# A change to a kernel

A Trainium2 kernel in raw Bass. Each change is traced through the code before it is run; then its result is given, and at the end why.

## The inputs

From the reference program:

~~~python
D_MODEL = 1024
BATCH = 1
SEQ = 512
DEPTH = 1
HEAD_DIM = 64
NA_HEADS = 8
NB_HEADS = 8
NB_KV_HEADS = 2
GRID_W = 64
NA_KH_MAX = 8
NA_KW = 16
WIN = 128
BLOCK = 128
ROPE_THETA = 10000.0
D_FF = 2816
EPS = 1e-6
WIDTH_A = NA_HEADS * HEAD_DIM
WIDTH_BQ = NB_HEADS * HEAD_DIM
WIDTH_BKV = NB_KV_HEADS * HEAD_DIM
D_IN = 3 * WIDTH_A + WIDTH_BQ + 2 * WIDTH_BKV + 2 * D_MODEL
SPLITS = (WIDTH_A, 2 * WIDTH_A, 3 * WIDTH_A,
          3 * WIDTH_A + WIDTH_BQ,
          3 * WIDTH_A + WIDTH_BQ + WIDTH_BKV,
          3 * WIDTH_A + WIDTH_BQ + 2 * WIDTH_BKV,
          3 * WIDTH_A + WIDTH_BQ + 2 * WIDTH_BKV + D_MODEL)
DEPTH_2 = 2
N_MIXERS = 2
CONV_K = 4
M_INNER = 2 * D_MODEL
M_HEADS = 4
M_DV = M_INNER // M_HEADS
M_DK = M_DV // 2
M_CHUNK = 64
R_WIDTH = 3 * D_MODEL // 2
R_BLOCKS = 8
R_BS = R_WIDTH // R_BLOCKS
LRU_C = 8.0
N_A = (DEPTH_2 + 1) // 2
N_B = DEPTH_2 // 2
_drawn_inputs = setup_inputs
def setup_inputs(seed=0):
    out = dict(first_inputs(seed))
    for name, value in second_inputs(seed + 1).items():
        if name != "x":
            out[name + "_2"] = value
    return out
def setup_inputs(seed=0):
    import zlib
    import numpy as np
    out = dict(_drawn_inputs(seed))
    spreads = {}
    factors = {'ffn1_norm': 3.975,
     'mix_norm': 8.0,
     'na_rpb': 5.038,
     'sink_logit': 8.0,
     'ffn2_norm': 4.755,
     'm_conv_b_2': 3.162,
     'm_b_i_2': 64.0,
     'm_skip_2': 3.59,
     'r_b_a_2': 55.734,
     'r_b_x_2': 29.102,
     'm_norm_w_2': 3.101}
    for name, (base, spread) in spreads.items():
        noise = np.random.default_rng([zlib.crc32(name.encode()), seed]).standard_normal(out[name].shape)
        drawn = base * np.exp(spread * noise) if base else spread * noise
        out[name] = __import__('jax').numpy.asarray(drawn.astype(out[name].dtype))
    for name, factor in factors.items():
        out[name] = (out[name] * factor).astype(out[name].dtype)
    return out
~~~

## The kernel

This version passes the check below. Parts that the changes do not touch are left out, as marked.

~~~python
from contextlib import ExitStack, contextmanager
import concourse.bass as bass
from concourse import mybir
F32 = mybir.dt.float32
F32R = mybir.dt.float32r
ACT = mybir.ActivationFunctionType
ALU = mybir.AluOpType
AX_X = mybir.AxisListType.X
P = 128
T = 512
D = 1024
DC = D // P
UB = 8
F_CHUNKS = 22
HD = 64
SCALE = HD ** -0.5
# ... lines 17 to 21 left out
RG_CHUNKS = 12
KEY_COL0 = (0, 8, 24, 32)
# ... lines 24 to 36 stand in the diff
U_HEAD0 = U_GATES + 1
U_PAIR0 = U_HEAD0 + M_HEADS * U_HEAD
U_ROUT = U_PAIR0 + 4 * U_PAIR
U_END = U_ROUT + 2 * DC
U_ALL = U_END + 3
G_FFN = 2 * F_CHUNKS + DC
# ... lines 43 to 48 stand in the diff
G_HEAD0 = G_GATES + 1
G_HEAD = 24
# ... lines 51 to 56 left out
V_SINK = 56
# ... lines 58 to 62 left out
V_ALL = V_PAIR + 4 * V_PER_PAIR
GATE_BLOCKS = [(0, 0), (1, 0), (0, 1), (1, 1), (2, 1), (1, 2), (2, 2)]
class Lin:
    def __init__(self, c, m=0, i=None):
        self.c, self.m, self.i = c, m, i
    def __add__(self, k):
        return Lin(self.c + k, self.m, self.i)
    def v(self, scale=1):
        return self.c * scale if self.i is None else self.i * (self.m * scale) + self.c * scale
    def half(self):
        return Lin(self.c // 2, self.m // 2, self.i)
    @property
    def slot(self):
        assert self.m % 2 == 0
        return self.c % 2
def of_head(i):
    return (lambda c, m: Lin(c, m, i)) if i is not None else (lambda c, m: Lin(c + m * (M_HEADS - 1)))
class Steps:
    def __init__(self, engine, sem):
        self.engine, self.sem, self.at = engine, sem, Lin(0)
    def __call__(self, ins):
        ins.then_inc(self.sem, 1)
        self.at = self.at + 1
    def wait(self):
        self.engine.wait_ge(self.sem, self.at.v())
# ... lines 88 to 94 left out
def build_program(nc, x_in, w_in, vec_in, bias_in, rope_in, maskb_in, ident_in, sel_in, causal_in, out):
    ctx = ExitStack()
    with ctx:
        def sb(name, shape, dt=F32, scope=ctx):
            return scope.enter_context(nc.sbuf_tensor(name, shape, dt))
        def sem(name):
            return ctx.enter_context(nc.semaphore(name))
        x = sb("x", [P, DC, T])
        rstd = sb("rstd", [P, T])
# ... lines 104 to 106 left out
        w_raw = sb("w_raw", [P, 2, UB * P])
        w_hi = sb("w_hi", [P, 2, UB * P], F32R)
        w_lo = sb("w_lo", [P, 2, UB * P], F32R)
        u_hi = sb("u_hi", [P, DC, T], F32R)
        u_lo = sb("u_lo", [P, DC, T], F32R)
        vecs = sb("vecs", [P, V_ALL])
        ones = sb("ones", [P, P])
        ident = sb("ident", [P, P])
        eps = sb("eps", [P, 1])
        with ExitStack() as s:
# ... lines 117 to 122 left out
        with ExitStack() as s:
            ya_hi = sb("ya_hi", [P, 4, T], F32R, s)
# ... lines 125 to 154 stand in the diff
            a_col = sb("a_col", [P, 4, 4], F32, s)
            a_head = sb("a_head", [P, 4], F32, s)
# ... lines 157 to 162 left out
            with ExitStack() as s2:
                g_rows = [sb(f"g_row{k}", [4, T], F32, s2) for k in range(10)]
# ... lines 165 to 173 left out
            pre = sb("pre", [P, 2, T], F32, s)
# ... lines 175 to 178 left out
        with ExitStack() as s:
# ... lines 180 to 189 left out
            decay = sb("decay", [P, 3, T], F32, s)
            tanh = sb("tanh", [P, 3, T], F32, s)
# ... lines 192 to 198 stand in the diff
        tab_loaded = sem("tab_loaded")
        ident_loaded = sem("ident_loaded")
# ... lines 201 to 204 left out
        hi_ready = sem("hi_ready")
        lo_ready = sem("lo_ready")
        unit_used = sem("unit_used")
        bank_read = sem("bank_read")
# ... lines 209 to 223 left out
        v_moved = sem("v_moved")
        cos_ready = sem("cos_ready")
        rotated = sem("rotated")
        bias_loaded = [sem("bias_loaded0"), sem("bias_loaded1")]
        scored = sem("scored")
        biased = sem("biased")
        row_max_ready = sem("row_max_ready")
        exp_ready = sem("exp_ready")
        prob_ready = sem("prob_ready")
        transposed = sem("transposed")
        prob_t_ready = sem("prob_t_ready")
        attended = sem("attended")
        att_hi_ready = sem("att_hi_ready")
        att_lo_ready = sem("att_lo_ready")
        sig_ready = sem("sig_ready")
        merged_ready = sem("merged_ready")
        merged_hi_ready = sem("merged_hi_ready")
        merged_lo_ready = sem("merged_lo_ready")
# ... lines 242 to 289 left out
        out_ready = sem("out_ready")
        stored = sem("stored")
# ... lines 292 to 305 stand in the diff
                sp.dma_start(w_raw[:, k, :], w_in[k]).then_inc(raw_loaded[k], 16)
            with sp.Fori(1, U_ALL // 2) as i:
                for k in range(2):
                    sp.wait_ge(lo_ready, i * 2 + (k - 1))
                    sp.dma_start(w_raw[:, k, :], w_in[bass.ds(i * 2 + k, 1)].rearrange("a p c -> (a p) c"))\
# ... lines 311 to 316 left out
        def _(pe):
            def product(o, pairs, n, last_of_unit=False, start=True, stop=True):
                ins = None
                for k, (b, hi, lo) in enumerate(pairs):
                    wh = w_hi[:, n.slot, b * P:(b + 1) * P]
                    wl = w_lo[:, n.slot, b * P:(b + 1) * P]
                    nc.tensor.matmul(o, wh, hi, start=start and k == 0, stop=False)
                    nc.tensor.matmul(o, wh, lo, start=False, stop=False)
                    ins = nc.tensor.matmul(o, wl, hi, start=False, stop=stop and k == len(pairs) - 1)
                if last_of_unit:
                    ins.then_inc(unit_used, 1)
                return ins
            def unit_ready(n):
                pe.wait_ge(lo_ready, (n + 1).v())
            def bank_free(g):
                pe.wait_ge(bank_read, (g + 1).v())
# ... lines 333 to 348 left out
            def ffn(f, q, nu, u0, g0):
# ... lines 350 to 357 left out
                with pe.Fori(0, DC // 2) as i:
                    for e in range(2):
                        n, g = Lin(u0 + 2 * F_CHUNKS + 3 * e, 6, i), Lin(g0 + 2 * F_CHUNKS + e, 2, i)
                        bank_free(g)
                        for part in range(3):
                            unit_ready(n + part)
                            ks = range(8 * part, min(8 * part + 8, F_CHUNKS))
# ... lines 365 to 374 left out
            for t in range(4):
                ins = nc.tensor.matmul(stat[:, t:t + 1], rstd[0:1, t * P:(t + 1) * P], ones[0:1, 0:1], start=True, stop=True)
            ins.then_inc(rcol_ready, 1)
            for part in range(4):
                n = Lin(U_MIX + 8 + part)
                unit_ready(n)
                for t in range(4):
                    tok = slice(t * P, (t + 1) * P)
                    for c in range(2):
# ... lines 384 to 387 left out
                        ins = nc.tensor.matmul(bank[3 + t][:, :], u_hi[:, k, tok], wl, start=False, stop=k == 7)
                ins.then_inc(unit_used, 1)
# ... lines 390 to 393 left out
            bank_free(g)
            for t in range(4):
                tok = slice(t * P, (t + 1) * P)
                for k in range(8):
                    wh, wl = w_hi[:, n.slot, k * P:(k + 1) * P], w_lo[:, n.slot, k * P:(k + 1) * P]
                    o = bank[g.slot][:, tok]
                    nc.tensor.matmul(o, u_hi[:, k, tok], wh, start=k == 0, stop=False)
                    nc.tensor.matmul(o, u_lo[:, k, tok], wh, start=False, stop=False)
                    ins = nc.tensor.matmul(o, u_hi[:, k, tok], wl, start=False, stop=k == 7)
            ins.then_inc(unit_used, 1)
            pe.wait_ge(bank_read, G_MIX + 14 + 2)
# ... lines 405 to 470 stand in the diff
            norm_stat(4)
            h0, gh0 = Lin(U_HEAD0), Lin(G_HEAD0)
# ... lines 473 to 476 left out
            for t in range(4):
                ins = nc.tensor.matmul(bank[3][:, 4 * t:4 * t + 4], g_rows[5][:, t * P:(t + 1) * P], ident[0:4, 0:4],
                                       start=True, stop=True)
            ins.then_inc(gates_pe, 1)
# ... lines 481 to 491 left out
            def head(i):
# ... lines 493 to 506 left out
                for si in range(4):
                    if si >= 2:
                        pe.wait_ge(sw_ready, of(si - 1, 4).v())
                    for e in range(2):
                        ins = nc.tensor.matmul(bank[3 + si % 2][:, si * P:T], k_m[:, e, si * P:(si + 1) * P],
                                               q_m[:, e, si * P:T], start=e == 0, stop=e == 1)
                    ins.then_inc(s_ready, 1)
                for part in range(2):
                    n = n0 + 9 + part
                    unit_ready(n)
                    for t in range(4):
                        tok = slice(t * P, (t + 1) * P)
                        for c in range(2):
# ... lines 520 to 524 left out
                            ins = nc.tensor.matmul(o, xm_hi[:, k, tok], wl, start=False, stop=k == 3)
# ... lines 526 to 529 left out
                for si in range(4):
                    ins = nc.tensor.matmul(bank[3][:, si * P:T], ones[:, :], sw[:, si, si * P:T], start=si == 0, stop=si == 3)
                ins.then_inc(den_ready, 1)
                for c in range(4):
                    for si in range(4):
                        ins = nc.tensor.matmul(bank[4 + c][:, si * P:T], v_m[:, si, c * P:(c + 1) * P],
# ... lines 536 to 597 left out
        def _(act):
# ... lines 599 to 604 left out
            def split_raw(n):
                act.wait_ge(raw_loaded[n.slot], (n.half() + 1).v(16))
                if n.i is not None or n.c >= 2:
                    act.wait_ge(unit_used, (n + (-1)).v())
                nc.scalar.activation(w_hi[:, n.slot, :], w_raw[:, n.slot, :], ACT.Copy).then_inc(hi_ready, 1)
            def norm_chunk(q, m, nu, gcol):
                act.wait_ge(sq_added, m.v() + 9 * q if m.i is not None else 9 * q + m.c)
                if nu is not None:
                    col = vecs[:, bass.ds(m.v() + gcol, 1)] if m.i is not None else vecs[:, gcol + m.c:gcol + m.c + 1]
                    nc.scalar.activation(at_chunk(u_hi, m), at_chunk(x, m), ACT.Copy, scale=col).then_inc(u_hi_ready, 1)
                nc.scalar.activation(sq[:, m.slot:m.slot + 1, :], at_chunk(x, m), ACT.Square).then_inc(sq_ready, 1)
            def at_chunk(t, m):
                return t[:, bass.ds(m.v(), 1), :] if m.i is not None else t[:, m.c:m.c + 1, :]
            def norm_rms(q):
                act.wait_ge(stat_ready, q + 1)
                nc.scalar.activation(rms[:, :], stat[:, :], ACT.Sqrt, bias=eps[:, 0:1], scale=1.0 / D).then_inc(rms_ready, 1)
            def ffn(f, q, q_next, nu_next, gcol, u0, g0):
                norm_rms(q)
                act.preload_act_table(ACT.Silu)
                with act.Fori(0, F_CHUNKS) as i:
# ... lines 625 to 630 left out
                    nc.scalar.activation(hid_hi[:, bass.ds(i, 1), :], hid[:, :].unsqueeze(1), ACT.Copy).then_inc(hid_hi_ready, 1)
# ... lines 632 to 647 left out
            with act.Fori(0, 4) as i:
                for e in range(2):
                    split_raw(Lin(U_MIX + 2 + e, 2, i))
            for k in range(4):
                split_raw(Lin(U_MIX + 10 + k))
            act.wait_ge(rcol_copied, 1)
            for t in range(4):
                nc.scalar.activation(v_a[:, t, :], bank[3 + t][:, :], ACT.Copy, scale=rstd_col[:, t:t + 1]).then_inc(va_ready, 1)
            for k in range(5):
                split_raw(Lin(U_MIX + 14 + k))
            split_raw(Lin(U_MIX + 19))
            act.wait_ge(bank_read, G_MIX + 13 + 2)
            vb_bank = bank[Lin(G_MIX + 13).slot]
# ... lines 661 to 708 stand in the diff
                    act.wait_ge(bank_read, Lin(G_WOUT0 + e + 3, 2, i).v())
                    norm_chunk(2, Lin(e, 2, i), 2, V_FFN2)
# ... lines 711 to 716 left out
            split_raw(Lin(U_GATES + 2))
            act.wait_ge(f_abs_ready, 1)
            nc.scalar.activation(g_rows[3][:, :], g_rows[2][:, :], ACT.Exp, scale=-1.0).then_inc(gates_act, 1)
            act.wait_ge(gates_act, 1)
            nc.scalar.activation(g_rows[4][:, :], g_rows[3][:, :], ACT.Ln, bias=1.0).then_inc(gates_act, 1)
            def inner_hi(n, g, c):
                split_raw(n + 2)
                act.wait_ge(bank_read, (g + 3).v())
                nc.scalar.activation(xm_hi[:, c, :], xm[:, c, 3:T + 3], ACT.Copy).then_inc(xm_hi_ready, 1)
# ... lines 726 to 733 left out
            nc.scalar.activation(g_rows[9][:, :], g_rows[8][:, :], ACT.Exp, scale=-1.0).then_inc(gates_act, 1)
# ... lines 735 to 738 left out
            def head(i):
                of = of_head(i)
                n0, g0 = of(U_HEAD0, U_HEAD), of(G_HEAD0, G_HEAD)
                def gate_act_of(j, n, g):
                    split_raw(n + 2)
                    act.wait_ge(bank_read, (g + 3).v())
                    dst, f = (o_sig, ACT.Sigmoid) if j < 4 else (z_act, ACT.Silu)
                    nc.scalar.activation(dst[:, j % 4, :], pre[:, j % 2, :], f).then_inc(oz_ready, 1)
                act.wait_ge(unit_used, (n0 + 4).v())
                act.wait_ge(xc_ready, of(4, 4).v())
                for c in range(4):
                    nc.scalar.activation(xy_hi[:, c, :], xc[:, c, :], ACT.Copy).then_inc(xc_hi_ready, 1)
                gate_act_of(0, n0 + 4, g0 + 4)
                gate_act_of(1, n0 + 5, g0 + 5)
                for si in range(4):
                    act.wait_ge(w_arg, of(si + 1, 4).v())
                    nc.scalar.activation(sw[:, si, si * P:T], sw[:, si, si * P:T], ACT.Exp).then_inc(w_exp, 1)
# ... lines 756 to 855 left out
        def _(dve):
# ... lines 857 to 863 left out
            def at_chunk(t, m):
                return t[:, bass.ds(m.v(), 1), :] if m.i is not None else t[:, m.c:m.c + 1, :]
            def split_lo(n):
                dve.wait_ge(hi_ready, (n + 1).v())
                nc.vector.tensor_tensor(w_lo[:, n.slot, :], w_raw[:, n.slot, :], w_hi[:, n.slot, :].bitcast(F32), ALU.subtract)\
                  .then_inc(lo_ready, 1)
            def lo_part(dst, src, hi):
                return nc.vector.tensor_tensor(dst, src, hi.bitcast(F32), ALU.subtract)
            def unit_done(n):
                dve.wait_ge(unit_used, (n + 1).v())
# ... lines 874 to 912 left out
            def convolve(dst, src, w, b, c):
                step(nc.vector.tensor_scalar(dst, src[:, c, 0:T], w(0), b, ALU.mult, ALU.add))
                for j in range(1, 4):
                    step.wait()
                    ins = nc.vector.scalar_tensor_tensor(dst, src[:, c, j:j + T], w(j), dst, ALU.mult, ALU.add)
# ... lines 918 to 927 left out
            for m in range(4):
# ... lines 929 to 932 left out
                nc.vector.tensor_tensor(qk_a[:, m, :].rearrange("p (j r c) -> p j r c", j=4, r=8),
                                        bank[g.slot][:, :].rearrange(by_window, j=4, r=8),
                                        rstd[:, :].rearrange(by_window, j=4, r=8), ALU.mult).then_inc(bank_read, 1)
            with dve.Fori(0, 2) as i:
                for e in range(2):
# ... lines 938 to 940 left out
                    nc.vector.tensor_tensor(qk_a[:, bass.ds(i * 2 + e + 4, 1), :], bank[g.slot][:, :].unsqueeze(1),
                                            rstd[:, :].unsqueeze(1), ALU.mult).then_inc(bank_read, 1)
# ... lines 943 to 947 left out
            for k in range(5):
                n, g = Lin(U_MIX + 12 + k), Lin(G_MIX + 8 + k)
                split_lo(n + 2)
                unit_done(n)
                scaled(unrot[:, :], g).then_inc(bank_read, 1)
                dve.wait_ge(bank_read, (g + 3).v())
                for b in range(4):
                    s0, d0 = 32 * b, 32 * (b ^ 1)
                    step(nc.vector.tensor_tensor(rot_sin[d0:d0 + 32, :], unrot[s0:s0 + 32, :], rope[s0:s0 + 32, 1, :], ALU.mult))
                step.wait()
# ... lines 958 to 1030 stand in the diff
                    split_lo(n + 2)
                    unit_done(n)
                    add_to_x(Lin(e, 2, i), g, 1.0)
# ... lines 1034 to 1036 left out
            for m in range(DC):
                nc.vector.scalar_tensor_tensor(x[:, m, :], x[:, m, :], vecs[:, V_FINAL + m:V_FINAL + m + 1], rstd[:, :],
# ... lines 1039 to 1048 left out
            nc.vector.tensor_tensor(f_row[:, :], gb[32:36, :], rstd[32:36, :], ALU.mult).then_inc(bank_read, 1)
            step.wait()
# ... lines 1051 to 1053 left out
            step.wait()
# ... lines 1055 to 1059 left out
            def inner_lo(of, h, c):
                dve.wait_ge(xm_hi_ready, of(4 * h + c + 1, 4).v())
                lo_part(xm_lo[:, c, :], xm[:, c, 3:T + 3], xm_hi[:, c, :]).then_inc(xm_lo_ready, 1)
# ... lines 1063 to 1075 left out
            step.wait()
            step(nc.vector.tensor_tensor_scan(cum_f[:, :], f_abs[:, :], f_log[:, :], 0.0, ALU.mult, ALU.add))
            step.wait()
# ... lines 1079 to 1287 left out
            def rc_lo_part(c, k3):
                dve.wait_ge(rc_hi_ready, (k3 + (c + 1)).v())
                lo_part(rc_lo[:, c, :], rc[:, c, :], rc_hi[:, c, :]).then_inc(rc_lo_ready, 1)
# ... lines 1291 to 1311 left out
        def _(pool):
            step = Steps(pool, pool_step)
            def norm_sum(q):
# ... lines 1315 to 1317 left out
                for m in range(DC):
                    pool.wait_ge(sq_ready, DC * q + m + 1)
                    pool.wait_ge(sq_added, 9 * q + m + 1)
                    nc.gpsimd.tensor_tensor(sumsq[:, :], sumsq[:, :], sq[:, m % 2, :], ALU.add).then_inc(sq_added, 1)
            norm_sum(0)
            norm_sum(1)
# ... lines 1324 to 1331 stand in the diff
                if k > 0:
                    pool.wait_ge(rotated, k)
                nc.gpsimd.tensor_tensor(rot_cos[:, :], unrot[:, :], rope[:, 0, :], ALU.mult).then_inc(cos_ready, 1)
                if k == 0:
                    pool.wait_ge(va_ready, 4)
                if k < 4:
# ... lines 1338 to 1346 stand in the diff
            pool.dma_start(sel[:, :, :], sel_in).then_inc(sel_loaded, 16)
            pool.dma_start(causal[:, :], causal_in).then_inc(causal_loaded, 16)
            norm_sum(4)
            pool.wait_ge(causal_loaded, 16)
            with pool.Fori(0, M_HEADS) as i, step.turns(i, M_HEADS, 2):
# ... lines 1352 to 1356 left out
                step(nc.gpsimd.tensor_tensor(hsum[:, :], hh[:, 0, :], hh[:, 1, :], ALU.add))
                pool.wait_ge(h_ready, Lin(3, 4, i).v())
                step.wait()
                step(nc.gpsimd.tensor_tensor(hsum[:, :], hsum[:, :], hh[:, 2, :], ALU.add))
                pool.wait_ge(h_ready, Lin(4, 4, i).v())
                step.wait()
                nc.gpsimd.tensor_tensor(hsum[:, :], hsum[:, :], hh[:, 3, :], ALU.add).then_inc(h_summed, 1)
# ... lines 1364 to 1391 left out
def weight_stream(a):
    import numpy as np
    units = []
    def columns(w, c, rows=range(8)):
        units.append(blocks(w, [(r, c) for r in rows]))
    def ffn(gate_w, up_w, down_w):
# ... lines 1398 to 1400 left out
        for c in range(DC):
            for part in range(3):
                columns(down_w, c, range(8 * part, min(8 * part + 8, F_CHUNKS)))
    order = np.concatenate([np.arange(HD * h, HD * (h + 1)) for j in range(4) for h in (j, j + 4)])
    ffn(a["ffn1_w_gate"][0], a["ffn1_w_up"][0], a["ffn1_w_down"][0])
    w = a["w_in"][0]
    for c in range(8):
        columns(w, c)
# ... lines 1409 to 1411 left out
    for c in range(4):
        columns(qb, c)
# ... lines 1414 to 1422 stand in the diff
        columns(a["w_out"][0], c)
    ffn(a["ffn2_w_gate"][0], a["ffn2_w_up"][0], a["ffn2_w_down"][0])
# ... lines 1425 to 1428 left out
    columns(gates, 0)
    for c in range(4):
        columns(w, c)
# ... lines 1432 to 1496 left out
    for kind, j in enumerate((0, 1, 3)):
# ... lines 1498 to 1508 left out
    half = HD // 2
# ... lines 1510 to 1512 left out
    rope = np.stack([np.tile(cos, (4, 1)), np.concatenate([sin, -sin, sin, -sin])], axis=1)
# ... lines 1514 to 1519 left out
    return rope.astype(np.float32), mask, np.eye(P, dtype=np.float32), sel, np.where(k >= q, 1, 0).astype(np.float32)
# ... lines 1521 to 1525 left out
    rope, mask, ident, sel, causal = tables()
# ... lines 1527 to 1539 left out
~~~

## The check

Each version is built for the chip and then run in the instruction-level simulator with its race detector on. The run must end, and the outputs must be finite and agree with the reference within bounds. A version can fail by a data race, a semaphore race, a deadlock, NaN or inf, wrong values, a read of memory that it has not written, or a refusal by the build. The simulator fills memory that was never written with NaN and refuses most reads of bytes that still belong to an earlier tile.

## Change 1, to the kernel above

~~~diff
--- before.py
+++ after.py
@@ -24,13 +24,16 @@
 BIAS_OF = (0, 1, 1, 2)
 U_FFN = 2 * F_CHUNKS + 3 * DC
 U_QKV = 18
-U_MERGE = 3 * DC
+U_GATE = 2 * DC
+U_BRANCH = DC
+U_MERGE = U_GATE + U_BRANCH
 U_WOUT = DC
 U_HEAD = 20
 U_PAIR = 8
 U_FFN1 = 0
 U_MIX = U_FFN1 + U_FFN
 U_MERGE0 = U_MIX + U_QKV
+U_BR0 = U_MERGE0 + U_GATE
 U_WOUT0 = U_MERGE0 + U_MERGE
 U_FFN2 = U_WOUT0 + U_WOUT
 U_GATES = U_FFN2 + U_FFN
@@ -43,6 +46,7 @@
 G_FFN1 = 0
 G_MIX = G_FFN1 + G_FFN
 G_MERGE0 = G_MIX + 14
+G_BR0 = G_MERGE0 + U_GATE
 G_WOUT0 = G_MERGE0 + 4 * DC
 G_FFN2 = G_WOUT0 + DC
 G_GATES = G_FFN2 + G_FFN
@@ -125,30 +129,32 @@
             ya_lo = sb("ya_lo", [P, 4, T], F32R, s)
             yb_hi = sb("yb_hi", [P, 4, T], F32R, s)
             yb_lo = sb("yb_lo", [P, 4, T], F32R, s)
+            gate_a = sb("gate_a", [P, DC, T], F32, s)
+            qk_a = sb("qk_a", [P, DC, T], F32, s)
+            gate_b = qk_a
             with ExitStack() as s2:
-                qk_a = sb("qk_a", [P, 8, T], F32, s2)
-                v_a = sb("v_a", [P, 4, T], F32, s2)
                 v_win = sb("v_win", [P, 4, 2, T], F32, s2)
+                bias = sb("bias", [P, 2, 2, 3 * 256], F32, s2)
                 qk_b = sb("qk_b", [P, 5, T], F32, s2)
                 v_b = sb("v_b", [P, 4, P], F32, s2)
-                bias = sb("bias", [P, 2, 3 * 256], F32, s2)
-                rope = sb("rope", [P, 2, T], F32, s2)
                 mask_b = sb("mask_b", [P, 3 * P], F32, s2)
                 rstd_col = sb("rstd_col", [P, 4], F32, s2)
-                unrot = sb("unrot", [P, T], F32, s2)
-                rot_cos = sb("rot_cos", [P, T], F32, s2)
-                rot_sin = sb("rot_sin", [P, T], F32, s2)
-                score = sb("score", [P, 2, 384], F32, s2)
-                prob = sb("prob", [P, 2, 384], F32, s2)
-                prob_t = sb("prob_t", [P, 2, 384], F32, s2)
                 row = sb("row", [P, 2, 8], F32, s2)
+                with ExitStack() as s3:
+                    rope = sb("rope", [P, 2, T], F32, s3)
+                    unrot = sb("unrot", [P, T], F32, s3)
+                    rot_cos = sb("rot_cos", [P, T], F32, s3)
+                    rot_sin = sb("rot_sin", [P, T], F32, s3)
+                    v_a = sb("v_a", [P, 4, T], F32, s3)
+                with ExitStack() as s3:
+                    prob = sb("prob", [P, 2, 2, 385], F32, s3)
+                    rope_rest = sb("rope_rest", [P, 1020], F32, s3)
+                    prob_t = sb("prob_t", [P, 2, 2, 384], F32, s3)
             with ExitStack() as s2:
                 merged_hi = sb("merged_hi", [P, DC, T], F32R, s2)
                 merged_lo = sb("merged_lo", [P, DC, T], F32R, s2)
-                gate_pre = sb("gate_pre", [P, 2, T], F32, s2)
-                gate_sig = sb("gate_sig", [P, 2, T], F32, s2)
                 branch = sb("branch", [P, 2, T], F32, s2)
-                merged = sb("merged", [P, T], F32, s2)
+                merged = sb("merged", [P, 2, T], F32, s2)
         with ExitStack() as s:
             neg_max = sb("neg_max", [P, M_HEADS, T], F32, s)
             floor = sb("floor", [P, M_HEADS, T], F32, s)
@@ -192,7 +198,8 @@
             pvec = sb("pvec", [P, V_PER_PAIR], F32, s)
             rate = sb("rate", [P, 5, RG_CHUNKS], F32, s)
             pair_rate = sb("pair_rate", [P, 2, 3], F32, s)
-        bank = [ctx.enter_context(nc.psum_tensor(f"bank{k}", [P, T], F32)) for k in range(8)]
+        banks = ctx.enter_context(nc.psum_tensor("banks", [P, 8, T], F32))
+        bank = [banks[:, k, :] for k in range(8)]
         stat = bank[2]
         x_loaded = [sem(f"x_loaded{k}") for k in range(4)]
         vec_loaded = sem("vec_loaded")
@@ -292,14 +299,18 @@
         block = ctx.enter_context(nc.Block())
         def grid(ap, c0, n):
             return ap.rearrange("p (r c) -> p r c", r=8)[:, :, c0:c0 + n]
-        A_TILES = [("a", m, j, e) for m in range(4) for j in range(4) for e in range(2)]
-        B_TILES = [("b", m, n, e) for m in range(4) for n in range(4) for e in range(2)]
-        TILES = A_TILES + B_TILES
+        PAIRS = [(kind, m, j) for kind in ("a", "b") for m in range(4) for j in range(4)]
+        N_PAIRS = len(PAIRS)
         def key_blocks(n):
             return [b for b in (n - 1, n, n + 1) if 0 <= b < 4]
-        def tile_keys(t):
-            kind, m, j, e = TILES[t]
+        def pair_keys(t):
+            kind, m, j = PAIRS[t]
             return 256 if kind == "a" else P * len(key_blocks(j))
+        def prob_cols(t):
+            kind, m, j = PAIRS[t]
+            return slice(0, 256) if kind == "a" else slice(384 - pair_keys(t), 384)
+        def scores_of(t):
+            return banks[:, 4 + 2 * (t % 2):6 + 2 * (t % 2), 0:pair_keys(t)]
         @block.sync
         def _(sp):
             for k in range(2):
@@ -405,66 +416,86 @@
             pe.wait_ge(va_ready, 4)
             pe.wait_ge(rotated, 5)
             pe.wait_ge(ident_loaded, 16)
-            for t in range(len(TILES) + 3):
-                if t < len(TILES):
-                    kind, m, j, e = TILES[t]
-                    half = slice(HD * e, HD * (e + 1))
+            for t in range(N_PAIRS + 2):
+                if t >= 2:
+                    s = t - 2
+                    kind, m, j = PAIRS[s]
+                    nk = pair_keys(s)
+                    pe.wait_ge(prob_ready, s + 1)
+                    if s >= 1:
+                        pe.wait_ge(prob_t_ready, s)
+                    if s == 16:
+                        pe.wait_ge(bank_read, G_MERGE0 + 7 + 3)
+                    for e in range(2):
+                        for b in range(nk // P):
+                            p0 = prob_cols(s).start + b * P
+                            o = bank[2][:, e * 256 + b * P:e * 256 + (b + 1) * P] if kind == "a" else bank[1 + e][:, b * P:(b + 1) * P]
+                            ins = nc.tensor.transpose(o, prob[:, s % 2, e, p0:p0 + P], ident[:, :])
+                    ins.then_inc(transposed, 1)
+                if t < N_PAIRS:
+                    kind, m, j = PAIRS[t]
+                    nk = pair_keys(t)
                     if t >= 2:
                         pe.wait_ge(biased, t - 1)
-                    o = bank[3 + t % 2][:, 0:tile_keys(t)]
-                    if kind == "a":
-                        q_t, k_t = qk_a[half, m, j * P:(j + 1) * P], grid(qk_a[half, 4 + m, :], KEY_COL0[j], 32)
-                    else:
-                        kb = key_blocks(j)
-                        q_t = qk_b[half, m, j * P:(j + 1) * P]
-                        k_t = qk_b[half, 4, kb[0] * P:(kb[-1] + 1) * P]
-                    nc.tensor.matmul(o, q_t, k_t, start=True, stop=True).then_inc(scored, 1)
-                if 2 <= t < len(TILES) + 2:
+                    for e in range(2):
+                        half = slice(HD * e, HD * (e + 1))
+                        if kind == "a":
+                            q_t, k_t = qk_a[half, m, j * P:(j + 1) * P], grid(qk_a[half, 4 + m, :], KEY_COL0[j], 32)
+                        else:
+                            kb = key_blocks(j)
+                            q_t, k_t = qk_b[half, m, j * P:(j + 1) * P], qk_b[half, 4, kb[0] * P:(kb[-1] + 1) * P]
+                        ins = nc.tensor.matmul(bank[4 + 2 * (t % 2) + e][:, 0:nk], q_t, k_t, start=True, stop=True)
+                    ins.then_inc(scored, 1)
+                    u = t // 2
+                    n = Lin(U_MERGE0 + u)
+                    o = bank[u % 2 if u < DC else 0]
+                    if t % 2 == 0:
+                        unit_ready(n)
+                        if u >= 2:
+                            pe.wait_ge(bank_read, G_MERGE0 + (u - 2 if u <= DC else u - 1) + 3)
+                    ks = range(4 * (t % 2), 4 * (t % 2) + 4)
+                    product(o[:, :], [(k, u_hi[:, k, :], u_lo[:, k, :]) for k in ks], n, t % 2 == 1,
+                            start=t % 2 == 0, stop=t % 2 == 1)
+                if t >= 2:
                     s = t - 2
-                    pe.wait_ge(prob_ready, s + 1)
-                    if s >= 2:
-                        pe.wait_ge(prob_t_ready, s - 1)
-                    for b in range(tile_keys(s) // P):
-                        ins = nc.tensor.transpose(bank[5 + s % 2][:, b * P:(b + 1) * P], prob[:, s % 2, b * P:(b + 1) * P],
-                                                  ident[:, :])
-                    ins.then_inc(transposed, 1)
-                if t >= 3:
-                    s = t - 3
-                    kind, m, j, e = TILES[s]
+                    kind, m, j = PAIRS[s]
+                    nb = pair_keys(s) // P
                     pe.wait_ge(prob_t_ready, s + 1)
                     if s == 0:
                         pe.wait_ge(v_moved, 16 * 16)
-                    if e == 0 and s >= 4:
-                        pe.wait_ge(att_lo_ready, s // 2 - 1)
-                    o = bank[(s // 2) % 2][HD * e:HD * (e + 1), 0:P]
-                    nb = tile_keys(s) // P
+                    if s % 4 == 0 and s >= 4:
+                        pe.wait_ge(att_lo_ready, s // 4)
                     for b in range(nb):
-                        if kind == "a":
-                            h = 2 * m + e
-                            v_t = v_win[:, j, b, h * HD:(h + 1) * HD]
-                        else:
-                            v_t = v_b[:, key_blocks(j)[b], e * HD:(e + 1) * HD]
-                        ins = nc.tensor.matmul(o, v_t, prob_t[:, s % 2, b * P:(b + 1) * P], start=b == 0, stop=b == nb - 1)
+                        for e in range(2):
+                            o = bank[3][HD * e:HD * (e + 1), j * P:(j + 1) * P]
+                            if kind == "a":
+                                v_t = v_win[:, j, b, (2 * m + e) * HD:(2 * m + e + 1) * HD]
+                            else:
+                                v_t = v_b[:, key_blocks(j)[b], e * HD:(e + 1) * HD]
+                            ins = nc.tensor.matmul(o, v_t, prob_t[:, s % 2, e, b * P:(b + 1) * P], start=b == 0, stop=b == nb - 1)
                     ins.then_inc(attended, 1)
-            pe.wait_ge(att_lo_ready, len(TILES) // 2)
-            with pe.Fori(0, DC // 2) as i:
-                for e in range(2):
-                    n, g = Lin(U_MERGE0 + 3 * e, 6, i), Lin(G_MERGE0 + 4 * e, 8, i)
-                    for k in range(2):
-                        unit_ready(n + k)
-                        pe.wait_ge(bank_read, (g + (k - 1)).v())
-                        product(bank[k][:, :], [(c, u_hi[:, c, :], u_lo[:, c, :]) for c in range(8)], n + k, True)
-                    unit_ready(n + 2)
-                    pe.wait_ge(bank_read, (g + 1).v())
-                    product(bank[3][:, :], [(k, ya_hi[:, k, :], ya_lo[:, k, :]) for k in range(4)], n + 2)
-                    product(bank[4][:, :], [(4 + k, yb_hi[:, k, :], yb_lo[:, k, :]) for k in range(4)], n + 2, True)
-            pe.wait_ge(merged_lo_ready, DC)
-            with pe.Fori(0, DC // 2) as i:
-                for e in range(2):
-                    n, g = Lin(U_WOUT0 + e, 2, i), Lin(G_WOUT0 + e, 2, i)
-                    unit_ready(n)
-                    bank_free(g)
-                    product(bank[g.slot][:, :], [(k, merged_hi[:, k, :], merged_lo[:, k, :]) for k in range(8)], n, True)
+            pe.wait_ge(att_lo_ready, N_PAIRS // 4)
+            pe.wait_ge(bank_read, G_BR0 + 2)
+            for c in range(DC):
+                n = Lin(U_BR0 + c)
+                unit_ready(n)
+                if c >= 4:
+                    pe.wait_ge(bank_read, G_BR0 + 2 * (c - 4) + 2 + 2)
+                b0 = 2 * (c % 4)
+                product(bank[b0][:, :], [(k, ya_hi[:, k, :], ya_lo[:, k, :]) for k in range(4)], n)
+                product(bank[b0 + 1][:, :], [(4 + k, yb_hi[:, k, :], yb_lo[:, k, :]) for k in range(4)], n, True)
+            n = Lin(U_WOUT0)
+            unit_ready(n)
+            pe.wait_ge(bank_read, G_BR0 + 2 * 4 + 2 + 2)
+            for k in range(DC):
+                pe.wait_ge(merged_lo_ready, k + 1)
+                product(bank[Lin(G_WOUT0).slot][:, :], [(k, merged_hi[:, k, :], merged_lo[:, k, :])], n, k == DC - 1,
+                        start=k == 0, stop=k == DC - 1)
+            for m in range(1, DC):
+                n, g = Lin(U_WOUT0 + m), Lin(G_WOUT0 + m)
+                unit_ready(n)
+                bank_free(g)
+                product(bank[g.slot][:, :], [(k, merged_hi[:, k, :], merged_lo[:, k, :]) for k in range(8)], n, True)
             ffn(1, 2, 2, U_FFN2, G_FFN2)
             norm_stat(3)
             first_unit(Lin(U_GATES), Lin(G_GATES), 3)
@@ -661,48 +692,52 @@
             for t in range(4):
                 ins = nc.scalar.activation(v_b[:, t, :], vb_bank[:, t * P:(t + 1) * P], ACT.Copy, scale=rstd_col[:, t:t + 1])
             ins.then_inc(bank_read, 1)
-            for t in range(len(TILES) + 3):
-                if t < len(TILES):
-                    kind, m, j, e = TILES[t]
-                    nk = tile_keys(t)
-                    act.wait_ge(row_max_ready, t + 1)
-                    if t >= 2:
-                        act.wait_ge(transposed, t - 1)
-                    r = row[:, t % 2, :]
-                    if kind == "b":
-                        h = m + 4 * e
-                        nc.scalar.activation(r[:, 3:4], vecs[:, V_SINK + h:V_SINK + h + 1], ACT.Exp, bias=r[:, 1:2])
-                    nc.scalar.activation(prob[:, t % 2, 0:nk], score[:, t % 2, 0:nk], ACT.Exp, bias=r[:, 1:2],
-                                         accum_out=r[:, 2:3]).then_inc(exp_ready, 1)
-                if 2 <= t < len(TILES) + 2:
+            def attended_hi(q):
+                act.wait_ge(attended, 4 * q + 4)
+                y = ya_hi if q < 4 else yb_hi
+                if q < 4:
+                    dst = y[:, q, :].rearrange("p (r j c) -> p j r c", j=4, r=8)
+                    nc.scalar.activation(dst, bank[3].rearrange("p (j r c) -> p j r c", j=4, r=8), ACT.Copy).then_inc(att_hi_ready, 1)
+                else:
+                    nc.scalar.activation(y[:, q - 4, :], bank[3][:, :], ACT.Copy).then_inc(att_hi_ready, 1)
+            for t in range(N_PAIRS + 2):
+                if t >= 6 and t % 4 == 2:
+                    attended_hi(t // 4 - 1)
+                if t >= 2:
                     s = t - 2
-                    nk = tile_keys(s)
+                    kind = PAIRS[s][0]
+                    nk = pair_keys(s)
                     act.wait_ge(transposed, s + 1)
+                    if s == 0:
+                        act.wait_ge(v_moved, 16 * 16)
                     if s >= 2:
                         act.wait_ge(attended, s - 1)
-                    nc.scalar.activation(prob_t[:, s % 2, 0:nk], bank[5 + s % 2][:, 0:nk], ACT.Copy).then_inc(prob_t_ready, 1)
-                if t >= 3 and (t - 3) % 2 == 1:
-                    s = t - 3
-                    kind, m, j, e = TILES[s]
-                    act.wait_ge(attended, s + 1)
-                    o = bank[(s // 2) % 2][:, 0:P]
-                    if kind == "a":
-                        nc.scalar.activation(grid(ya_hi[:, m, :], 16 * j, 16), o.rearrange("p (r c) -> p r c", r=8), ACT.Copy)\
-                          .then_inc(att_hi_ready, 1)
-                    else:
-                        nc.scalar.activation(yb_hi[:, m, j * P:(j + 1) * P], o, ACT.Copy).then_inc(att_hi_ready, 1)
+                    src = bank[2][:, :].rearrange("p (e k) -> p e k", e=2) if kind == "a" else banks[:, 1:3, 0:nk]
+                    nc.scalar.activation(prob_t[:, s % 2, :, 0:nk], src, ACT.Copy).then_inc(prob_t_ready, 1)
+                if t < N_PAIRS:
+                    kind, m, j = PAIRS[t]
+                    act.wait_ge(row_max_ready, t + 1)
+                    r = row[:, t % 2, :]
+                    cols = slice(0, 256) if kind == "a" else slice(384 - pair_keys(t), 385)
+                    for e in range(2):
+                        p = prob[:, t % 2, e, cols]
+                        ins = nc.scalar.activation(p, p, ACT.Exp, bias=r[:, e:e + 1], accum_out=r[:, 2 + e:3 + e])
+                    ins.then_inc(exp_ready, 1)
+                if t % 2 == 0 and t >= 2:
+                    split_raw(Lin(U_MERGE0 + t // 2 + 1))
+            attended_hi(7)
             act.preload_act_table(ACT.Sigmoid)
-            with act.Fori(0, DC // 2) as i:
-                for e in range(2):
-                    n, g = Lin(U_MERGE0 + 3 * e, 6, i), Lin(G_MERGE0 + 4 * e, 8, i)
-                    for k in range(2):
-                        split_raw(n + k + 2)
-                        act.wait_ge(bank_read, (g + k + 3).v())
-                        nc.scalar.activation(gate_sig[:, k, :], gate_pre[:, k, :], ACT.Sigmoid).then_inc(sig_ready, 1)
-                    split_raw(n + 4)
-                    act.wait_ge(merged_ready, Lin(e + 1, 2, i).v())
-                    nc.scalar.activation(merged_hi[:, bass.ds(i * 2 + e, 1), :], merged[:, :].unsqueeze(1), ACT.Copy)\
-                      .then_inc(merged_hi_ready, 1)
+            def gates_of(c):
+                act.wait_ge(bank_read, G_MERGE0 + DC + c + 3)
+                for pre in (gate_a, gate_b):
+                    nc.scalar.activation(pre[:, c, :], pre[:, c, :], ACT.Sigmoid).then_inc(sig_ready, 1)
+            gates_of(0)
+            for c in range(DC):
+                split_raw(Lin(U_BR0 + 2 + c))
+                if c + 1 < DC:
+                    gates_of(c + 1)
+                act.wait_ge(merged_ready, c + 1)
+                nc.scalar.activation(merged_hi[:, c, :], merged[:, c % 2, :], ACT.Copy).then_inc(merged_hi_ready, 1)
             with act.Fori(0, DC // 2) as i:
                 for e in range(2):
                     split_raw(Lin(U_WOUT0 + 2 + e, 2, i))
@@ -958,73 +993,78 @@
                 dve.wait_ge(cos_ready, k + 1)
                 nc.vector.tensor_tensor(qk_b[:, k, :], rot_cos[:, :], rot_sin[:, :], ALU.add).then_inc(rotated, 1)
             split_lo(Lin(U_MIX + 19))
-            for t in range(len(TILES) + 4):
-                if t < len(TILES):
-                    kind, m, j, e = TILES[t]
-                    nk = tile_keys(t)
-                    h = 2 * m + e if kind == "a" else m + 4 * e
+            def gate_scaled_at(u):
+                unit_done(Lin(U_MERGE0 + u))
+                dst = gate_a[:, u, :] if u < DC else gate_b[:, u - DC, :]
+                nc.vector.tensor_tensor(dst, bank[u % 2 if u < DC else 0][:, :], rstd[:, :], ALU.mult).then_inc(bank_read, 1)
+            def attended_lo(q):
+                dve.wait_ge(att_hi_ready, q + 1)
+                if q < 4:
+                    shape = "p (r j c) -> p j r c"
+                    ins = lo_part(ya_lo[:, q, :].rearrange(shape, j=4, r=8), bank[3].rearrange("p (j r c) -> p j r c", j=4, r=8),
+                                  ya_hi[:, q, :].rearrange(shape, j=4, r=8))
+                else:
+                    ins = lo_part(yb_lo[:, q - 4, :], bank[3][:, :], yb_hi[:, q - 4, :])
+                ins.then_inc(att_lo_ready, 1)
+            for t in range(N_PAIRS + 2):
+                if t % 2 == 0 and 2 <= t <= N_PAIRS:
+                    gate_scaled_at(t // 2 - 1)
+                if 1 <= t < N_PAIRS + 1:
+                    s = t - 1
+                    cols = prob_cols(s)
+                    nk = pair_keys(s)
+                    r = row[:, s % 2, :]
+                    dve.wait_ge(exp_ready, s + 1)
+                    step(nc.vector.reciprocal(r[:, 4:6], r[:, 2:4]))
+                    step.wait()
+                    p = prob[:, s % 2, :, cols]
+                    nc.vector.tensor_tensor(p, p, r[:, 4:6].unsqueeze(2).to_broadcast([P, 2, nk]), ALU.mult).then_inc(prob_ready, 1)
+                if t >= 6 and t % 4 == 2:
+                    attended_lo(t // 4 - 1)
+                if t < N_PAIRS:
+                    kind, m, j = PAIRS[t]
+                    cols = prob_cols(t)
+                    nk = pair_keys(t)
+                    if t >= 2:
+                        dve.wait_ge(transposed, t - 1)
                     dve.wait_ge(scored, t + 1)
-                    if kind == "a" and j == 0:
-                        dve.wait_ge(bias_loaded[h % 2], 16 * (h // 2 + 1))
+                    r = row[:, t % 2, :]
                     if kind == "a":
-                        table = bias[:, h % 2, BIAS_OF[j] * 256:(BIAS_OF[j] + 1) * 256]
+                        if j == 0:
+                            dve.wait_ge(bias_loaded[m % 2], 32 * (m // 2 + 1))
+                        table = bias[:, m % 2, :, BIAS_OF[j] * 256:(BIAS_OF[j] + 1) * 256]
                     else:
                         off = 0 if j > 0 else P
-                        table = mask_b[:, off:off + nk]
-                    r = row[:, t % 2, :]
-                    nc.vector.scalar_tensor_tensor(score[:, t % 2, 0:nk], bank[3 + t % 2][:, 0:nk], SCALE, table,
-                                                   ALU.mult, ALU.add).then_inc(biased, 1)
+                        table = mask_b[:, off:off + nk].unsqueeze(1).to_broadcast([P, 2, nk])
+                        step(nc.vector.tensor_copy(prob[:, t % 2, :, 384:385],
+                                                   vecs[:, V_SINK + m:V_SINK + m + 5:4].unsqueeze(2)))
+                    nc.vector.scalar_tensor_tensor(prob[:, t % 2, :, cols], scores_of(t), SCALE, table, ALU.mult, ALU.add)\
+                        .then_inc(biased, 1)
                     dve.wait_ge(biased, t + 1)
-                    step(nc.vector.reduce_max(r[:, 0:1], score[:, t % 2, 0:nk], AX_X))
-                    step.wait()
-                    if kind == "a":
-                        nc.vector.tensor_scalar(r[:, 1:2], r[:, 0:1], -1.0, None, ALU.mult).then_inc(row_max_ready, 1)
-                    else:
-                        nc.vector.tensor_scalar(r[:, 1:2], r[:, 0:1], vecs[:, V_SINK + h:V_SINK + h + 1], -1.0,
-                                                ALU.max, ALU.mult).then_inc(row_max_ready, 1)
-                if 1 <= t < len(TILES) + 1:
-                    s = t - 1
-                    kind = TILES[s][0]
-                    nk = tile_keys(s)
-                    r = row[:, s % 2, :]
-                    dve.wait_ge(exp_ready, s + 1)
-                    if kind == "a":
-                        step(nc.vector.reciprocal(r[:, 5:6], r[:, 2:3]))
-                    else:
-                        step(nc.vector.tensor_tensor(r[:, 4:5], r[:, 2:3], r[:, 3:4], ALU.add))
+                    if kind == "b":
                         step.wait()
-                        step(nc.vector.reciprocal(r[:, 5:6], r[:, 4:5]))
-                    step.wait()
-                    nc.vector.tensor_scalar(prob[:, s % 2, 0:nk], prob[:, s % 2, 0:nk], r[:, 5:6], None, ALU.mult)\
-                      .then_inc(prob_ready, 1)
-                if t >= 4 and (t - 4) % 2 == 1:
-                    s = t - 4
-                    kind, m, j, e = TILES[s]
-                    dve.wait_ge(att_hi_ready, s // 2 + 1)
-                    o = bank[(s // 2) % 2][:, 0:P]
-                    if kind == "a":
-                        lo_part(grid(ya_lo[:, m, :], 16 * j, 16), o.rearrange("p (r c) -> p r c", r=8),
-                                grid(ya_hi[:, m, :], 16 * j, 16)).then_inc(att_lo_ready, 1)
-                    else:
-                        lo_part(yb_lo[:, m, j * P:(j + 1) * P], o, yb_hi[:, m, j * P:(j + 1) * P]).then_inc(att_lo_ready, 1)
-            with dve.Fori(0, DC // 2) as i:
-                for e in range(2):
-                    n, g = Lin(U_MERGE0 + 3 * e, 6, i), Lin(G_MERGE0 + 4 * e, 8, i)
-                    for k in range(2):
-                        split_lo(n + k + 2)
-                        unit_done(n + k)
-                        nc.vector.tensor_tensor(gate_pre[:, k, :], bank[k][:, :], rstd[:, :], ALU.mult).then_inc(bank_read, 1)
-                    split_lo(n + 4)
-                    unit_done(n + 2)
-                    dve.wait_ge(sig_ready, Lin(2 * e + 2, 4, i).v())
-                    for k in range(2):
-                        nc.vector.tensor_tensor(branch[:, k, :], bank[3 + k][:, :], gate_sig[:, k, :], ALU.mult)\
-                          .then_inc(bank_read, 1)
-                    dve.wait_ge(bank_read, (g + 6).v())
-                    nc.vector.tensor_tensor(merged[:, :], branch[:, 0, :], branch[:, 1, :], ALU.add).then_inc(merged_ready, 1)
-                    dve.wait_ge(merged_hi_ready, Lin(e + 1, 2, i).v())
-                    m = Lin(e, 2, i)
-                    lo_part(at_chunk(merged_lo, m), merged[:, :].unsqueeze(1), at_chunk(merged_hi, m)).then_inc(merged_lo_ready, 1)
+                        cols = slice(cols.start, 385)
+                    nc.vector.tensor_reduce(r[:, 0:2], prob[:, t % 2, :, cols], AX_X, ALU.max, negate=True).then_inc(row_max_ready, 1)
+                    if t % 2 == 1 and t >= 3:
+                        split_lo(Lin(U_MERGE0 + t // 2 + 1))
+            split_lo(Lin(U_BR0 + 1))
+            attended_lo(7)
+            def merged_lo_part(c):
+                dve.wait_ge(merged_hi_ready, c + 1)
+                lo_part(merged_lo[:, c, :], merged[:, c % 2, :], merged_hi[:, c, :]).then_inc(merged_lo_ready, 1)
+            for c in range(DC):
+                n = Lin(U_BR0 + c)
+                split_lo(n + 2)
+                unit_done(n)
+                dve.wait_ge(sig_ready, 2 * c + 2)
+                for k, sig in enumerate((gate_a, gate_b)):
+                    nc.vector.tensor_tensor(branch[:, k, :], bank[2 * (c % 4) + k][:, :], sig[:, c, :], ALU.mult)\
+                      .then_inc(bank_read, 1)
+                if c > 0:
+                    merged_lo_part(c - 1)
+                dve.wait_ge(bank_read, G_BR0 + 2 * c + 2 + 2)
+                nc.vector.tensor_tensor(merged[:, c % 2, :], branch[:, 0, :], branch[:, 1, :], ALU.add).then_inc(merged_ready, 1)
+            merged_lo_part(DC - 1)
             with dve.Fori(0, DC // 2) as i:
                 for e in range(2):
                     n, g = Lin(U_WOUT0 + e, 2, i), Lin(G_WOUT0 + e, 2, i)
@@ -1324,8 +1364,8 @@
             pool.wait_ge(stat_ready, 2)
             pool.dma_start(rope[:, :, :], rope_in).then_inc(tab_loaded, 16)
             pool.dma_start(mask_b[:, :], maskb_in).then_inc(tab_loaded, 16)
-            for h in range(2):
-                pool.dma_start(bias[:, h, :], bias_in[h]).then_inc(bias_loaded[h], 16)
+            for h in range(4):
+                pool.dma_start(bias[:, h // 2, h % 2, :], bias_in[h]).then_inc(bias_loaded[h // 2], 16)
             pool.wait_ge(tab_loaded, 32)
             for k in range(5):
                 pool.wait_ge(bank_read, G_MIX + 8 + k + 3)
@@ -1338,9 +1378,9 @@
                     for r in range(4):
                         p0 = (r % 2) * 64 + KEY_COL0[k]
                         pool.dma_start(v_win[32 * r:32 * r + 32, k, :, :], v_a[p0:p0 + 32, r // 2::2, :]).then_inc(v_moved, 16)
-            for h in range(2, 8):
-                pool.wait_ge(biased, 8 * (h // 2))
-                pool.dma_start(bias[:, h % 2, :], bias_in[h]).then_inc(bias_loaded[h % 2], 16)
+            for h in range(4, 8):
+                pool.wait_ge(biased, 4 * (h // 2 - 1))
+                pool.dma_start(bias[:, h // 2 % 2, h % 2, :], bias_in[h]).then_inc(bias_loaded[h // 2 % 2], 16)
             for q in range(2, 4):
                 norm_sum(q)
             pool.wait_ge(stat_ready, 4)
@@ -1414,9 +1454,9 @@
     columns(w, 16)
     columns(w, 17)
     wb = a["w_branch_b"][0][order]
+    for c in range(2 * DC):
+        columns(w, 18 + c)
     for c in range(DC):
-        columns(w, 18 + c)
-        columns(w, 26 + c)
         units.append(np.concatenate([blocks(a["w_branch_a"][0], [(r, c) for r in range(4)])[:, :4 * P],
                                      blocks(wb, [(r, c) for r in range(4)])[:, :4 * P]], axis=1))
     for c in range(DC):
~~~

### Trace

1. Hunks in order.
 - Constants: `U_GATE` = 16, `U_BRANCH` = 8, `U_BR0`, `G_BR0`; unit total stays 24.
 - SBUF: `gate_a` and `qk_a` move outward, `gate_b = qk_a`; `score`, `gate_pre`, `gate_sig` go; `prob`, `rope_rest`, `prob_t` overlay `rope`..`v_a`; `merged` gets two slots.
 - PSUM: one tensor `banks`, with `bank[k]` as views.
 - Tile helpers become pair helpers (32 pairs of two heads).
 - PE: scores in banks 4-7, transposes in 2 (then 1 and 2), attention output in 3, gate units in 0 and 1 meanwhile; then branches and w_out.
 - ACT and DVE: the matching loops, with the sink as column 384 of `prob`.
 - Pool: bias loads two per slot. Host: gate columns first, then branch units.

2. Units and groups. `U_MIX` = 68, `U_MERGE0` = 86, `U_BR0` = 102, `U_WOUT0` = 110. The host sends columns 18..33, eight branch units, then w_out, matching. `G_MIX` = 52, `G_MERGE0` = 66, `G_BR0` = 82, `G_WOUT0` = 98. Reads of `bank_read`: 16 gates plus 2 x 8 branches = 32 = `4 * DC`. `bank_free(g)` waits g+1 for group g-2, so group G is finished at G+3.

3. Do the weight splits keep pace? `U_MIX + 18` and `+ 19` are units 86 and 87. ACT at even t from 2 to 32 splits units 88..103; DVE at odd t from 3 to 31 makes 88..102, then `split_lo(Lin(U_BR0 + 1))` makes 103. The c loop covers 104..111, and the w_out loop continues at 112. ACT at t=2 needs unit 86 used, which PE finishes at t=1. PE at t=4 needs unit 88, made by DVE at the end of t=3. No unit is skipped.

4. Gate banks. u=2 waits for group 0; u=8 (bank 0) waits for group 6, its last user; u=9 waits for group 8. `gate_scaled_at(8)` opens DVE t=18, while PE at t=18 asks for it after scoring; it depends only on PE t=17. Each u runs half at even t, half at odd t, with start and stop set accordingly. For kind b the transposes enter bank 1 at s=16, after `pe.wait_ge(bank_read, G_MERGE0 + 7 + 3)`. Bank 0 alone serves u>=8.

5. Can the attention loop deadlock? PE t needs `prob_ready` t-1 (DVE t-1), `prob_t_ready` t-2 (ACT t-1), `biased` t-1 (DVE t-2). DVE t needs `exp_ready` t (ACT t-1), `transposed` t-1 and `scored` t+1, both early in PE t. At t=6: PE ended t=5 with `attended` = 4; ACT opens t=6 with `attended_hi(0)`; DVE does `attended_lo(0)` before it asks for `scored` 7; PE has s=4 waiting for `att_lo_ready` 1 only after its transposes and scores. The last: `attended` = 32 at PE t=33, then q=7 on ACT and DVE. Every edge points backwards.

6. PSUM sharing. Score pair t goes to banks 4,5 or 6,7 after `biased` covers pair t-2. Bank 2 (and 1) is rewritten only after `prob_t_ready` s. Bank 3 collects four j columns; ACT reads at 4q+4, DVE after ACT, PE after DVE. The two e groups lie on partitions 0-63 and 64-127, different quadrants, and the Trainium skill's PSUM page makes the start flag clear per bank x quadrant, so the interleaving of e within b is harmless. Successive j groups in one quadrant are closed before the next start.

7. The overlay. Floats from the s3 start: `rope` 0-1024, `unrot` to 1536, `rot_cos` to 2048, `rot_sin` to 2560, `v_a` to 4608. `prob` is 0-1540, `rope_rest` to about 2560, `prob_t` about 2560-4096. Is `prob` written while `rope` is read? DVE writes after `scored` 1, and PE scored after `rotated` 5, which follows `cos_ready` 5. Is `prob_t` written while the DMAs still read `v_a`? ACT at s=0 waits `v_moved, 16 * 16`, all sixteen DMAs.

8. `gate_b` over `qk_a`: first written at DVE t=18, when `scored` 18 has been met; kind a scores end at pair 15. `gate_a` has its own bytes. `merged_hi`, `merged_lo`, `branch` and `merged` lie over `v_win`, `bias`, `qk_b` and `v_b`; the first write follows `unit_done(U_BR0)`, issued after `att_lo_ready` 8.

9. Softmax values. `vecs[:, V_SINK + m:V_SINK + m + 5:4]` gives m and m+4, the old `m + 4 * e`. Kind b with two blocks uses columns 128..384; the maximum and exponent run to 385, so the sum includes the sink; the multiply stops at 384. The copy is closed by `step.wait()` before the reduce, the scores by `biased` t+1. The transposes start at `prob_cols(s).start`. `negate=True` supplies the bias sign the removed multiply gave. Slot reuse waits `transposed, t - 1`. `row` columns 0:2, 2:4, 4:6 are disjoint, with reuse behind `exp_ready` and `transposed`.

10. Bias: h=0..3 fill two slots, 32 counts each; h=4,5 wait `biased` 4, h=6,7 wait 8; DVE waits `32 * (m // 2 + 1)`, the full count, as two DMAs share one semaphore.

11. Operands. `scores_of` spans two banks; the skill's errata page allows one instruction to read several. Only one input is in PSUM. The four-dimensional views match those of the passing `qk_a` multiply. The (r j c) to (j r c) map matches the way `qk_a` was written.

12. Branches. c=4 reuses bank 0 after c=0's reads (`G_BR0 + 4`); w_out's first group is in bank 98 % 2 = 0, whose last user is c=4, awaited. m=1 through `bank_free` waits for 100, every branch read. Does DVE overwrite `branch` at c+1 before the add of c reads it? `split_lo(n + 2)` needs the ACT split issued after `merged_ready` c+1, which closes it. `merged[c % 2]` is reused after `merged_lo_part(c - 2)`, issued at c-1 and covered by the `bank_read` wait before the add; ACT's read is awaited in `merged_lo_part(c - 2)`. `sig_ready` 2c+2 follows `gates_of(c)`, itself after group 8+c.

13. Space. The scope peaks at 8192 + 8192 + 10644 + 4608 = 31636 floats, against 28308 before: 13 KiB more. Visible permanent tensors sum to 19201 floats, besides `vecs` and lines 104-106. If those lines hold about 2048 floats and `vecs` about 280, the total is near 53165 floats, 212660 bytes, against about 208 KiB. The deciding lines are left out; the printed ones show no overflow.

14. Forecast: order, counts and values close on the printed lines. The riskiest access is `prob_t` over `v_a`, closed by ACT's `v_moved` wait. The remaining doubt is SBUF space, which would be a build refusal. A pass is expected.

Verdict before the run: it passes the check (chance of passing: 77 in 100).

### Result

The version passed the check. It also gave the right result on a Trainium2 chip.

## Why change 1 passed

A near version failed with a data race:

~~~text
RaceCondition: Single-core race (core 0)
READ(w_raw) without proper synchronization with prior op WRITE(w_raw) that updates raw_loaded1 to 720, but this READ only waited on raw_loaded1 >= 704. The prior op is SDMA packets on HWDGE queue of SP (qSPDynamicHW) engines 0,1,2,3,4,5,6,7,8,9,10,11,12,13,14,15 (#89 on engine 0).
Prior Instruction I-76 :  SP DMACopy out=[dt.float32@w_raw_set+1024:[[2048, 128], [1, 1024]], R64[SP_bcreg0_lo:SP_bcreg0_hi]] in=[dt.float32@weights_set:R[SP_tmp_74][[1024, 128], [1, 1024]], R64[SP_bcreg0_lo:SP_bcreg0_hi]] queue=qSPDynamicHW mode=Copy oob_is_err=True cce_op=AluOpType.bypass single_packet=False ant_dge_precooked=True  update:S[raw_loaded1]+=16
[cut]
~~~

From that version to this one:

~~~diff
--- before.py
+++ after.py
@@ -1046,5 +1046,5 @@
                         cols = slice(cols.start, 385)
                     nc.vector.tensor_reduce(r[:, 0:2], prob[:, t % 2, :, cols], AX_X, ALU.max, negate=True).then_inc(row_max_ready, 1)
-                    if t % 2 == 1:
+                    if t % 2 == 1 and t >= 3:
                         split_lo(Lin(U_MERGE0 + t // 2 + 1))
             split_lo(Lin(U_BR0 + 1))
~~~

The place most easily broken is the weight stream, where each unit must be split once. Before the attention loop DVE runs `split_lo(Lin(U_MIX + 19))`, unit 87. The new loop then splits unit 86 + t // 2 + 1; at t=1 that is 87 again. `if t % 2 == 1 and t >= 3:` makes t=3 the first trip, unit 88, and t=31 gives 102.

The near version lacked `and t >= 3`. Its message fits: 704 = 16 x 44 is the slot-1 load of unit 87, and 720 = 16 x 45 that of unit 89. The first split of unit 87 brings `lo_ready` to 88, and `sp.wait_ge(lo_ready, i * 2 + (k - 1))` for i=44, k=1 asks for 88, so SP refills slot 1. A second split of unit 87 then reads `w_raw` during that load. `split_lo` waits only on `hi_ready`, which carries raw_loaded1 no further than 704. The message does not name the reading instruction; the repeated DVE split fits it, and the version that differs only in dropping that split passed.

The deciding rule comes from the code: `lo_ready` counts splits, and SP takes that count as permission to overwrite. The message confirms the unordered pair. The near version on a chip: not run.

The trace in hindsight. The forecast was right. Step 3 decided it: it counted DVE "at odd t from 3 to 31" as units 88..102, with 87 split before the loop and 103 after it, so no unit is skipped or repeated. Recounting found one slip, without effect on the forecast: step 1 says that `gate_a` moves outward, but `gate_a` is a new tensor and only `qk_a` moves. Step 13 rested on a guess, "If those lines hold about 2048 floats and `vecs` about 280", because the deciding lines are left out; the accepted build settles that the space suffices, though not the guessed sizes. Step 3 did not spell out that a repeated split would read the `w_raw` slot while SP refills it, which is what the near version showed.

To carry over. When a change moves the splits of a streamed weight buffer into a new loop, list the unit of every trip together with those split just before and after it. Check that none is repeated, since the loader takes the split count as leave to refill the slot.
